# A change to a kernel

A Trainium2 kernel in raw Bass. Each change is traced through the code before it is run; then its result is given, and at the end why.

## The inputs

From the reference program:

~~~python
D_MODEL = 1024
BATCH = 1
SEQ = 512
DEPTH = 1
DEC_BATCH = 8
DEC_SEQ = 1
PAST_LEN = 4096
PAGE_SIZE = 128
FOX_HEADS = 8
FOX_HEAD_DIM = 64
FOX_WIDTH = FOX_HEADS * FOX_HEAD_DIM
Q_BLOCK = 128
FORGET_BIAS_INIT = 3.0
GDN_HEADS = 4
GDN_HEAD_DIM = 128
GDN_WIDTH = GDN_HEADS * GDN_HEAD_DIM
CONV_WIDTH = 4
CONV_CH = 3 * GDN_WIDTH
CHUNK = 64
D_FF = 2816
EPS = 1e-6
SPLIT_SIZES = (FOX_WIDTH, FOX_WIDTH, FOX_WIDTH, FOX_HEADS, CONV_CH, GDN_HEADS, GDN_HEADS, GDN_WIDTH, D_MODEL, D_MODEL)
P_IN = 3 * FOX_WIDTH + FOX_HEADS + CONV_CH + 2 * GDN_HEADS + GDN_WIDTH + 2 * D_MODEL
kernel_name = "fox_gdn_parallel_macaron_step"
~~~

The reference program's inputs, by name, type and shape:

~~~text
x_prompt: float32 [1, 512, 1024]
x_sample: float32 [8, 1, 1024]
cache_k: float32 [1, 320, 128, 8, 64]
cache_v: float32 [1, 320, 128, 8, 64]
cache_logf: float32 [1, 320, 128, 8]
state_gdn: float32 [1, 8, 4, 128, 128]
state_conv: float32 [1, 8, 3, 1536]
page_table: int32 [8, 32]
ffn1_norm_pre: float32 [1, 1024]
ffn1_w_gate: float32 [1, 1024, 2816]
ffn1_w_up: float32 [1, 1024, 2816]
ffn1_w_down: float32 [1, 2816, 1024]
ffn1_norm_post: float32 [1, 1024]
mix_norm_pre: float32 [1, 1024]
w_in: float32 [1, 1024, 5648]
fox_forget_bias: float32 [1, 8]
gdn_conv_w: float32 [1, 4, 1536]
gdn_dt_bias: float32 [1, 4]
gdn_a_log: float32 [1, 4]
gdn_out_norm: float32 [1, 128]
w_branch_fox: float32 [1, 512, 1024]
w_branch_gdn: float32 [1, 512, 1024]
w_out: float32 [1, 1024, 1024]
mix_norm_post: float32 [1, 1024]
ffn2_norm_pre: float32 [1, 1024]
ffn2_w_gate: float32 [1, 1024, 2816]
ffn2_w_up: float32 [1, 1024, 2816]
ffn2_w_down: float32 [1, 2816, 1024]
ffn2_norm_post: float32 [1, 1024]
~~~

## The kernel

This version passes the check below. Parts that the changes do not touch are left out, as marked.

~~~python
from contextlib import ExitStack
import numpy as np
import concourse.bass as bass
from concourse import mybir
F32 = mybir.dt.float32
F32R = mybir.dt.float32r
I32 = mybir.dt.int32
ALU = mybir.AluOpType
ACT = mybir.ActivationFunctionType
AX = mybir.AxisListType
P = 128
D = 1024
KD = D // P
SEQ = 512
NS = 8
T = SEQ + NS
# ... lines 17 to 25 left out
C = 64
NCH = SEQ // C
# ... lines 28 to 33 left out
Q0, K0, V0, CV0, Z0, NPROJ = 0, 4, 8, 12, 24, 28
# ... lines 35 to 37 left out
def program(nc, a):
    ctx = ExitStack()
    with ctx:
        start_of = {}
        def sb(name, shape, dt=F32, scope=ctx):
            start_of[name] = -(-nc.sbuf_base // 32) * 32
            return scope.enter_context(nc.sbuf_tensor(name, shape, dt))
        def over(name, shape, dt, tensor, skip=0):
            return nc.alloc_sbuf_tensor_at(name, shape, dt, offset=start_of[tensor] + 4 * skip)
        def sem(name):
            return ctx.enter_context(nc.semaphore(name))
# ... lines 49 to 55 left out
        psum = ctx.enter_context(nc.psum_tensor("psum", [P, 8, 512], F32))
# ... lines 57 to 77 left out
        def load_stream(eng, dram, blocks, n0, nk, first=True):
# ... lines 79 to 83 left out
        def split_high(act, n, u, nk, guard=True):
# ... lines 85 to 87 left out
            act.activation(w_high[:, u, 0:nk, :], w_raw[:, u, 0:nk, :], ACT.Copy).then_inc(high_done, 1)
        def split_low(dve, n, u, nk):
            dve.wait_ge(high_done, n + 1)
            dve.tensor_tensor(w_low[:, u, 0:nk, :], w_raw[:, u, 0:nk, :],
                              w_high[:, u, 0:nk, :].bitcast(F32), ALU.subtract).then_inc(low_done, 1)
# ... lines 93 to 134 left out
        def squares_dve(dve, k):
# ... lines 136 to 138 left out
            dve.tensor_tensor(h_f[:, 0, :], sq[:, 0, :] if k == 1 else h_f[:, 0, :], sq[:, k % 2, :],
                              ALU.add).then_inc(norm_sum, 2 if k == 1 else 1)
        def weighted_act(act, h_high, vcol, m0, n, r0, block_n):
            for k in range(KD):
# ... lines 143 to 151 left out
                act.activation(h_high[:, k, :], x[:, k, :], ACT.Copy, scale=vecs[:, vcol + k:vcol + k + 1]
# ... lines 153 to 228 left out
        def scaled_act(act, h_high, m0):
            for k in range(KD):
                act.wait_ge(h_ready, k + 1)
                act.activation(h_high[:, k, :], h_f[:, k % 2, :], ACT.Copy).then_inc(h_high_done, 1)
# ... lines 233 to 235 left out
        def residual_dve(dve, y, vcol, weight, n, r0):
            dve.wait_ge(norm_rec, n + 1)
            for k in range(KD):
# ... lines 239 to 243 left out
                dve.scalar_tensor_tensor(out=x[:, k, :], in0=res_tmp[:, k % 2, :], scalar=weight, in1=x[:, k, :],
                                         op0=ALU.mult, op1=ALU.add).then_inc(x_new, 1)
# ... lines 246 to 252 left out
        def residual_pool(pool, r0):
            for k in range(KD):
                pool.wait_ge(res_scaled, r0 + k + 1)
                pool.tensor_tensor(x[:, k, :], x[:, k, :], res_tmp[:, k % 2, :], ALU.add).then_inc(x_new, 1)
# ... lines 257 to 263 left out
        def ffn(which, w_gu, w_dn, v_pre, v_post, store, mixed=None):
# ... lines 265 to 271 left out
            with ExitStack() as scope:
# ... lines 273 to 313 left out
                def _(act):
# ... lines 315 to 324 left out
                    def high(m, u):
                        act.wait_ge(hid_f, m + (f0 + 1))
                        act.activation(a_high[:, ds(m) if not isinstance(m, int) else slice(m, m + 1), :],
                                       af[:, u:u + 1, :], ACT.Copy).then_inc(hid_high, 1)
# ... lines 329 to 342 left out
                    def down(m, tail=False):
                        for u in range(2):
# ... lines 345 to 354 left out
                            act.activation(dst, pair(u), ACT.Copy).then_inc(y_copied, 1)
# ... lines 356 to 363 left out
                def _(dve):
                    if which == 0:
                        split_low(dve, n0, 0, KD)
                        for k in range(KD):
                            weighted_low(dve, h_high, h_low, v_pre, m0, k)
                            if k == 0:
                                split_low(dve, n0 + 1, 1, KD)
                            else:
                                squares_dve(dve, k)
                    else:
                        for k in range(KD):
                            residual_scaled(dve, mixed, V_POSTM, norm_n - 1, r0 - KD, k)
                            if k == 1:
                                split_low(dve, n0 + 1, 1, KD)
# ... lines 378 to 381 left out
                    def body(m, tail=False):
                        for u in range(2):
# ... lines 384 to 386 left out
                            if begun:
                                split_low(dve, n0 + 2, 0, KD)
                                split_low(dve, n0 + 3, 1, KD)
# ... lines 390 to 395 left out
                            if not begun:
                                split_low(dve, m * 2 + (n0 + 2 * u + 2), 0, nk)
                                split_low(dve, m * 2 + (n0 + 2 * u + 3), 1, nk)
# ... lines 399 to 413 left out
                    def down(m, tail=False):
                        for u in range(2):
                            if not (tail and u == 1):
                                split_low(dve, m * 2 + (nb + 2 * u + 2), 0, NKD)
                                split_low(dve, m * 2 + (nb + 2 * u + 3), 1, NKD)
# ... lines 419 to 423 left out
                    if which == 0:
                        split_low(dve, nb + 2 * KD, 0, KD)
                        split_low(dve, nb + 2 * KD + 1, 1, KD)
# ... lines 427 to 465 left out
        def mixer():
            mix = ctx.enter_context(ExitStack())
            proj = sb("proj", [P, SLOTS, T], F32, mix)
            rows = sb("rows", [96, T], F32, mix)
            cum = sb("cum", [96, SEQ], F32, mix)
# ... lines 471 to 479 left out
            core(proj, rows, cum, h_high, h_low, fox_o, gdn_o, onew, zt, z_in)
# ... lines 481 to 483 left out
        def core(proj, rows, cum, h_high, h_low, fox_o, gdn_o, onew, zt, z_in):
            n0 = count["block"]
            norm_n, m0 = norms[0], hcount[0]
            NB = NPROJ + 16
            R, J = 2, 4
            NG = PAGES // 4
            NQ = SEQ // P
            NI = GH * NS
            tiles = [(h, i) for h in range(HEADS) for i in range(NQ)]
# ... lines 493 to 496 left out
            KP1 = NB - KEY1
# ... lines 498 to 512 left out
            lin_out = sem("block_out_taken")
# ... lines 514 to 519 left out
            small_dve = sem("small_vector_steps")
            small_act = sem("small_scalar_steps")
            stored = sem("proj_stored")
# ... lines 523 to 538 left out
            vb_done = sem("new_values_spread")
            nv_pe = sem("new_values_turned")
            scan_dve = sem("forget_sums")
            nbias = sem("sample_max_ready")
            p_exp = sem("sample_exp_done")
            p_sum = sem("sample_sum_steps")
            pt_pe = sem("prob_transposed")
            pt_act = sem("prob_copied")
            om_done = sem("sample_out_masked")
            so_pe = sem("sample_out_turned")
            so_copy = sem("sample_out_copied")
# ... lines 550 to 555 stand in the diff
            f_rec = sem("fox_sums_inverted")
            f_tok = sem("fox_out_scaled")
            fo_turn = sem("fox_out_turned")
            qz_done = sem("queries_apart")
            cr_zero = sem("forget_parts_cleared")
            cr_high = sem("forget_high_part")
            cr_low = sem("forget_low_part")
            sel_done = sem("selectors_rounded")
            gb_zero = sem("g_beta_cleared")
            ident_done = sem("identity_rounded")
            z_dve = sem("gated_steps")
# ... lines 567 to 600 left out
            p_act = sem("prep_scalar")
            p_dve = sem("prep_vector")
            p_raw = sem("prep_pairs")
            p_last = sem("prep_last")
# ... lines 605 to 622 left out
            with ExitStack() as scope:
# ... lines 624 to 634 left out
                coef = sb("coef", [96, 1], F32, scope)
# ... lines 636 to 639 left out
                gl = sb("g_last", [P, NCH], F32, scope)
                neg_g = sb("neg_g", [P, NQ, GH], F32, scope)
# ... lines 642 to 645 left out
                wz = over("small_z", [96, T], F32, "sq")
                wb = over("small_beta", [96, T], F32, "sq", T)
                wl = over("small_log", [96, T], F32, "root")
                wsum = over("small_sum", [96, T], F32, "factor")
# ... lines 650 to 678 left out
                cr = over("forget_parts", [P, SEQ], F32R, "rows")
# ... lines 680 to 686 left out
                lt = over("lower_t", [P, GH, SEQ], F32, "w_high")
# ... lines 688 to 691 left out
                tmp = over("gdn_tmp", [P, 4, SEQ], F32, "sq")
                KB, KBE, KH, DT = range(4)
                vtok = proj[:, V0:V0 + NQ, 0:SEQ]
# ... lines 695 to 701 left out
                def pr(t, p):
                    return t[:, p * P:(p + 1) * P]
                def pairs(t):
                    return t.rearrange("p (n k) -> p n k", n=NQ)
                def over_pairs(t):
                    return t.rearrange("p (o k) -> p o k", o=1).broadcast_to([P, NQ, P])
# ... lines 708 to 711 left out
                def _(sp):
# ... lines 713 to 760 left out
                    n_merge = n0 + NB
# ... lines 762 to 769 left out
                    sp.wait_ge(stored, 48)
                    for u in range(2):
                        sp.wait_ge(spilled[u], 16 * (NB - Z0) // 2)
                @block.gpsimd
                def _(pool):
# ... lines 775 to 787 left out
                    def keep(n):
                        pool.wait_ge(lin_out, n + 1)
# ... lines 790 to 800 left out
                    pool.wait_ge(small_dve, 8)
                    pool.dma_start(a["o_logf"], rows[0:HEADS, :]).then_inc(stored, 16)
                    pool.wait_ge(stored, 16)
                    pool.memset(cr[:, :].bitcast(F32), 0.0).then_inc(cr_zero, 1)
                    pool.wait_ge(tails, 9)
                    pool.dma_start(a["o_tail"], tail[:, :, :]).then_inc(stored, 16)
                    pool.wait_ge(lin_out, Z0)
                    pool.dma_start(a["o_proj"], proj[:, K0:V0 + 4, :]).then_inc(stored, 16)
                    pool.wait_ge(idx_done, 2)
                    for n in range(Z0, NB):
# ... lines 811 to 823 left out
                    pool.wait_ge(block_used, n0 + NB)
# ... lines 825 to 827 left out
                    def level_part(i):
                        if i >= 2:
                            pool.wait_ge(l_pe, GH + i - 1)
                        pool.tensor_tensor(pairs(lo_[i % 2][:, :]), pairs(lt[:, i % GH, :]), over_pairs(lev[:, 1 + i // GH, :]),
                                           ALU.mult).then_inc(l_mask, 1)
                    def gdn_step(kind, i):
                        if kind == "inverse" and i == 0:
                            pool.wait_ge(stored, 48)
# ... lines 836 to 841 left out
                        elif kind == "solve" and i == 0:
                            pool.wait_ge(p_dve, 9 * GH)
# ... lines 844 to 855 left out
                def _(act):
                    scaled_act(act, h_high, m0)
                    act.wait_ge(small_in, 32)
                    act.activation(w16_high[:, :, :], w16[:, :, :], ACT.Copy).then_inc(small_act, 1)
                    def block_out(n):
                        if n + 2 < NB:
# ... lines 862 to 864 left out
                        if n < Z0:
                            if n == 10:
                                act.wait_ge(small_dve, 8)
                            act.activation(halves(proj[:, slot_of(n), :]), pair(u), ACT.Copy).then_inc(lin_out, 1)
                        else:
# ... lines 870 to 872 left out
                            act.activation(halves(spill[:, u, :]), pair(u), func).then_inc(lin_out, 1)
                    def small_steps():
                        act.wait_ge(small_dve, 3)
                        act.activation(wl[:, :], wl[:, :], ACT.Exp).then_inc(small_act, 1)
                        act.activation(coef[:, :], vecs[0:96, V_ALOG:V_ALOG + 1], ACT.Exp).then_inc(small_act, 1)
                        act.activation(wb[64:96, :], wz[64:96, :], ACT.Exp, scale=-1.0).then_inc(small_act, 1)
                        act.wait_ge(small_act, 2)
                        act.activation(wl[:, :], wl[:, :], ACT.Ln, bias=1.0).then_inc(small_act, 1)
# ... lines 881 to 902 left out
                    def prob_copy(r, g):
                        act.wait_ge(pt_pe, NG * r + g + 1)
                        act.activation(sc[:, g * 512:(g + 1) * 512], psum[:, 3 if r else 4 + g % 2, :], ACT.Copy).then_inc(pt_act, 1)
                    for n in range(NB):
# ... lines 907 to 911 left out
                        if n == 9:
                            act.wait_ge(fin, 32)
                            act.activation(sel[:, :, :], sel_raw[:, :, :], ACT.Copy)
                            act.activation(causal[:, :], causal_raw[:, :], ACT.Copy).then_inc(sel_done, 1)
# ... lines 916 to 947 left out
                        if n == 20:
# ... lines 949 to 953 left out
                            act.wait_ge(small_dve, 8)
                            act.activation(erow[32:64, :], rows[32:64, new], ACT.Exp).then_inc(decay_new, 1)
# ... lines 956 to 959 left out
                                prob_exp(0, g)
                        if n == 22:
                            prob_exp(0, 6)
                            prob_exp(0, 7)
                            new_exp(0)
                        if n in (24, 25):
                            for c in range(2 * n - 40, 2 * n - 38):
                                conv_silu(c)
                    act.wait_ge(s_stored, 32)
                    act.activation(ident_r[:, :], ident[:, :], ACT.Copy).then_inc(ident_done, 1)
# ... lines 970 to 975 stand in the diff
                        act.wait_ge(spilled[u], 16 * (NB - Z0) // 2)
                    def gdn_step(kind, i):
                        if kind == "spread":
                            act.wait_ge(p_bc, i + 1)
                            if i:
                                act.wait_ge(p_dve, 9 * i)
                            act.activation(eg[:, :], psum[:, 5, :], ACT.Exp).then_inc(p_act, 1)
                            act.wait_ge(p_neg, 2)
                            for p in range(NQ):
# ... lines 985 to 991 stand in the diff
                                act.wait_ge(p_turn, 3 * i + n + 1)
                                act.activation(dst[:, i, :], psum[:, (7, 5, 6)[n], :], ACT.Copy).then_inc(p_tok, 1)
                        elif kind == "inverse":
                            act.wait_ge(l_pe, i + 1)
                            act.activation(dm[:, i, :], psum[:, 5 + i % 3, :], ACT.Copy).then_inc(l_act, 1)
                        elif kind == "level" and i < HL:
                            act.wait_ge(l_pe, GH + i + 1)
                            if i >= GH:
                                act.wait_ge(w_pe, i - GH + 1)
                            act.activation(tmp[:, i % GH, :], psum[:, 5, :], ACT.Copy).then_inc(l_act, 1)
                        elif kind == "solve":
                            act.wait_ge(w_pe, HL + i + 1)
                            act.activation(vbt[:, i, :], psum[:, 6, :], ACT.Copy).then_inc(w_act, 1)
                            act.activation(dm[:, i, :], psum[:, 7, :], ACT.Copy).then_inc(w_act, 1)
                        elif kind == "update" and i % 2:
                            p = i // 2
                            act.wait_ge(c_out, p + 1)
                            act.activation(cv[:, 0:GH, p * P:(p + 1) * P], psum[:, 7, :].rearrange("p (h k) -> p h k", h=GH),
                                           ACT.Copy).then_inc(c_copy, 1)
# ... lines 1011 to 1017 left out
                    def turned(t):
# ... lines 1019 to 1022 left out
                        act.activation(prt[:, t % 2, 0:S], psum[:, t % 2, 0:S], ACT.Copy).then_inc(ft_copy, 1)
                    def out(c):
                        act.wait_ge(fo_turn, c + 1)
                        act.activation(fox_high[:, c, 0:SEQ], psum[:, 2, :], ACT.Copy).then_inc(fo_high, 1)
# ... lines 1027 to 1030 left out
                    for t in range(N + 2):
# ... lines 1032 to 1065 left out
                        if t == N + 1:
                            act.wait_ge(so_copy, R)
                            act.activation(fox_high[:, :, SEQ:T], so[:, :, :], ACT.Copy).then_inc(so_copy, 1)
                            for h in range(GH):
                                act.wait_ge(z_dve, h + 1)
                                act.activation(gdn_high[:, h, :], cv[:, h, :], ACT.Copy).then_inc(z_high, 1)
                    out(3)
                @block.vector
                def _(dve):
                    scaled_dve(dve, V_PREM, h_high, h_low, norm_n, m0)
                    dve.wait_ge(ptb_loaded, 16 * 9)
                    for r in range(R):
                        dve.scalar_tensor_tensor(out=idx[:, r, :], in0=ptb[:, r, :], scalar=float(HEADS),
                                                 in1=hrow[:, :].broadcast_to([P, PAGES]), op0=ALU.mult,
                                                 op1=ALU.add).then_inc(idx_done, 1)
                    dve.wait_ge(small_act, 1)
                    dve.tensor_tensor(w16_low[:, :, :], w16[:, :, :], w16_high[:, :, :].bitcast(F32),
                                      ALU.subtract).then_inc(small_dve, 1)
                    split_low(dve, n0 + 2, 0, KD)
                    split_low(dve, n0 + 3, 1, KD)
                    dve.wait_ge(small_pe, 1)
                    dve.wait_ge(h_low_done, m0 + KD)
                    dve.tensor_scalar(halves(wz[:, :]), psum[0:96, 4:6, 0:HT], vecs[0:96, V_BIAS:V_BIAS + 1],
                                      vecs[0:96, V_SIGN:V_SIGN + 1], ALU.add, ALU.mult).then_inc(small_dve, 1)
                    dve.wait_ge(small_dve, 2)
                    dve.scalar_tensor_tensor(out=wl[:, :], in0=wz[:, :], scalar=-1.0, in1=wz[:, :],
# ... lines 1092 to 1109 stand in the diff
                            dve.wait_ge(kv_used, PAGES)
                        for c in range(4):
                            for u in range(2):
# ... lines 1113 to 1118 stand in the diff
                    def forgets(r):
                        dve.wait_ge(nf_taken, 1)
                        if r:
                            dve.wait_ge(kv_used, 2 * PAGES)
                        dve.tensor_copy(sc[:, 0:1], st[:, r, FN:FN + 1]).then_inc(scan_dve, 1)
                        dve.wait_ge(lf_loaded, 16 * PAGES * (r + 1))
                        dve.wait_ge(scan_dve, 2 * r + 1)
                        dve.tensor_tensor_scan(sc[:, 0:PAGES * P], ones[:, 0:1].broadcast_to([P, PAGES * P]),
                                               sc[:, 0:PAGES * P], 0.0, ALU.mult, ALU.add).then_inc(scan_dve, 1)
                    def forget_parts():
                        dve.wait_ge(cr_zero, 1)
                        dve.tensor_scalar(cr[0:8, :], cum[0:8, :], -DH ** 0.5, None, ALU.mult).then_inc(cr_high, 1)
                        dve.wait_ge(cr_high, 1)
                        dve.scalar_tensor_tensor(out=cr[32:40, :], in0=cum[0:8, :], scalar=-DH ** 0.5,
                                                 in1=cr[0:8, :].bitcast(F32), op0=ALU.mult,
                                                 op1=ALU.subtract).then_inc(cr_low, 1)
                    def take_scores(r, g):
# ... lines 1136 to 1138 left out
                        dve.scalar_tensor_tensor(out=sc[:, at], in0=psum[:, key_bank[r][g], :], scalar=DH ** -0.5,
                                                 in1=sc[:, at], op0=ALU.mult, op1=ALU.add).then_inc(sc_dve, 1)
# ... lines 1141 to 1156 left out
                    def values_spread(r):
                        dve.wait_ge(lin_out, Z0)
# ... lines 1159 to 1165 left out
                    def probs_sum(r):
                        dve.wait_ge(p_exp, (NG + 1) * (r + 1))
                        dve.tensor_reduce(st[:, r, RI:RI + 1], st[:, r, RS:RS + NG], AX.X, ALU.add).then_inc(p_sum, 1)
                        dve.wait_ge(p_sum, 3 * r + 1)
                        dve.tensor_tensor(st[:, r, RI:RI + 1], st[:, r, RI:RI + 1], st[:, r, PN:PN + 1],
                                          ALU.add).then_inc(p_sum, 1)
                        dve.wait_ge(p_sum, 3 * r + 2)
                        dve.reciprocal(st[:, r, RI:RI + 1], st[:, r, RI:RI + 1]).then_inc(p_sum, 1)
                    def masked(r):
# ... lines 1175 to 1181 left out
                        dve.tensor_tensor(om_r[:, :], om_r[:, :], psum[:, 4 if r else 6, :], ALU.add).then_inc(om_done, 1)
# ... lines 1183 to 1190 left out
                    def conv(c):
                        src, dst = proj[:, CV0 + 1 + c, :], proj[:, CV0 + c, :]
                        dve.wait_ge(lin_out, 5 + c)
# ... lines 1194 to 1200 left out
                        for d in range(1, 4):
                            dve.wait_ge(cs, 4 * c + d)
                            dve.scalar_tensor_tensor(out=dst[:, d:SEQ], in0=src[:, 0:SEQ - d], scalar=w[:, 3 - d:4 - d],
                                                     in1=dst[:, d:SEQ], op0=ALU.mult, op1=ALU.add).then_inc(cs, 1)
                    def conv_new():
                        wv = vecs[:, V_CONV:V_CONV + 48].rearrange("p (n i) -> p n i", i=4)
                        dve.wait_ge(lin_out, 16)
# ... lines 1208 to 1212 left out
                        for i in range(3):
# ... lines 1214 to 1217 left out
                            dve.tensor_tensor(cnew[:, :, :], cnew[:, :, :], tap[:, :, :], ALU.add).then_inc(c_new, 1)
# ... lines 1219 to 1240 left out
                    def new_deltas():
# ... lines 1242 to 1255 left out
                        dve.tensor_tensor(onew[:, :], sm[:, T1, :], sm[:, T2, :], ALU.add).then_inc(g_dve, 1)
# ... lines 1257 to 1265 left out
                        dve.wait_ge(g_dve, 13)
                        dve.wait_ge(l_dve, 8)
                        delta_rows(0)
                        delta_rows(1)
                    def new_states(g):
                        dve.wait_ge(g_pe, 4 + g)
                        for i in range(4):
                            n = 4 * g + i
                            ins = dve.scalar_tensor_tensor(out=s0[:, n, :], in0=s0[:, n, :], scalar=sm[:, EGS, n:n + 1],
                                                           in1=psum[:, 7, i * P:(i + 1) * P], op0=ALU.mult, op1=ALU.add)
# ... lines 1276 to 1285 stand in the diff
                        if n == 8:
                            forgets(0)
                            take_scores(0, 0)
                            take_scores(0, 1)
                        if 8 < n <= 20 and n % 2 == 1 and n > KEY0 + 4:
                            take_scores(0, (n - KEY0 - 1) // 2)
                        if n == 10:
                            forget_parts()
                        if 9 <= n < 21:
                            if n == 20:
                                new_score(0)
# ... lines 1297 to 1310 left out
                        if n == 22:
                            queries(1)
# ... lines 1313 to 1336 left out
                    dve.wait_ge(p_neg, 1)
                    dve.tensor_scalar(neg_g[:, :, :], psum[:, 7, 0:NQ * GH].rearrange("p (n h) -> p n h", h=GH),
                                      -1.0, None, ALU.mult).then_inc(p_neg, 1)
                    def queries_apart(c):
                        if c:
                            dve.wait_ge(fs_pe, 8 * c)
                        q = proj[64:128, Q0 + c, 0:SEQ]
                        dve.tensor_copy(qz[64:128, :], q).then_inc(qz_done, 1)
                        dve.wait_ge(qz_done, 2 * c + 2)
                        dve.memset(q, 0.0).then_inc(qz_done, 1)
# ... lines 1347 to 1361 stand in the diff
                        dve.tensor_reduce(stat[:, t, 0:1], psum[:, t % 2, 0:S], AX.X, ALU.max).then_inc(f_neg, 1)
                        dve.wait_ge(f_neg, 2 * t + 1)
                        dve.tensor_scalar(stat[:, t, 0:1], stat[:, t, 0:1], -DH ** -0.5, None,
                                          ALU.mult).then_inc(f_neg, 1)
                    def inverted(t):
                        dve.wait_ge(f_exp, t + 1)
                        dve.reciprocal(stat[:, t, 2:3], stat[:, t, 1:2]).then_inc(f_rec, 1)
                    def out_scaled(t):
                        h, i = tiles[t]
                        at = slice(i * P + DH * (h % 2), i * P + DH * (h % 2) + DH)
# ... lines 1372 to 1375 left out
                        dve.tensor_scalar(otok[:, at], psum[:, 2, at], stat[:, t, 2:3], None, ALU.mult).then_inc(f_tok, 1)
                    def low(c):
                        dve.wait_ge(fo_high, c + 1)
                        dve.tensor_tensor(fox_low[:, c, 0:SEQ], psum[:, 2, :], fox_high[:, c, 0:SEQ].bitcast(F32),
                                          ALU.subtract).then_inc(fo_low, 1)
                    def gdn_step(kind, i):
                        if kind == "spread":
                            k, v = cv[:, 4 + i, 0:SEQ], cv[:, 8 + i, 0:SEQ]
                            dve.wait_ge(p_bc, i + 1)
                            if i:
# ... lines 1386 to 1402 stand in the diff
                            dve.wait_ge(p_act, 3 * i + 3)
# ... lines 1404 to 1410 stand in the diff
                            dve.wait_ge(p_dve, 9 * i + 7)
                            dve.tensor_tensor(pairs(e_t[:, i, :]), pairs(lt[:, i, :]), over_pairs(lev[:, 0, :]),
                                              ALU.mult).then_inc(p_dve, 1)
                            dve.wait_ge(p_dve, 9 * i + 9)
                            dve.tensor_tensor(pairs(e_t[:, i, :]), over_pairs(ident[:, :]), pairs(e_t[:, i, :]),
                                              ALU.subtract).then_inc(l_upd, 1)
                        elif kind == "level" and i:
                            n, h = i - 1, (i - 1) % GH
                            dve.wait_ge(w_pe, n + 1)
                            if n < HL - GH:
# ... lines 1421 to 1425 left out
                        elif kind == "state":
                            p, r = i // 2, C * (i % 2)
# ... lines 1428 to 1430 left out
                            rest = vbt[r:r + C, :, p * P:(p + 1) * P]
                            dve.tensor_tensor(rest, rest, psum[r:r + C, 5, :].rearrange("p (h k) -> p h k", h=GH),
                                              ALU.subtract).then_inc(c_dve, 1)
                        elif kind == "update":
                            dve.wait_ge(c_pe, 2 * i + 2)
                            for h in range(GH):
                                ins = dve.scalar_tensor_tensor(out=S[:, h, :], in0=S[:, h, :], scalar=egl[:, h, i:i + 1],
                                                               in1=psum[:, 6, h * P:(h + 1) * P], op0=ALU.mult, op1=ALU.add)
# ... lines 1439 to 1479 left out
                def _(pe):
                    def products(n):
                        u = n % 2
                        if n >= 2:
                            pe.wait_ge(lin_out, n - 1)
                        block_products(pe, n + n0, u, range(KD), u, h_high, h_low, 0, True, True,
                                       by_chunk=(h_low_done, m0) if n == 0 else None)
                    def small_products():
                        pe.wait_ge(small_dve, 1)
# ... lines 1489 to 1496 left out
                    def new_forgets():
                        pe.wait_ge(small_dve, 8)
                        for r in range(R):
                            for j in range(J):
                                mm = pe.matmul(psum[32 * j:32 * j + 32, 7, r:r + 1], ident[0:8, 0:32],
                                               rows[0:8, SEQ + J * r + j:SEQ + J * r + j + 1], start=True, stop=True)
                        mm.then_inc(nf_pe, 1)
                    def new_score(r):
                        pe.wait_ge(qbd_done, 8 * r + 9)
                        pe.wait_ge(lin_out, 20)
# ... lines 1507 to 1514 left out
                                               stop=(c == 3))
                        mm.then_inc(ns_pe, 1)
                    def key_pair(r, k):
                        g, u = k // 2, 2 * (k % 2)
                        if u == 0:
                            pe.wait_ge(qbd_done, 8 * r + 9)
                            if g in bank_before[r]:
                                pe.wait_ge(sc_dve, NG * r + bank_before[r][g] + 1)
                            elif r and g < 2:
                                pe.wait_ge(pt_act, NG - 1 + g)
# ... lines 1525 to 1531 stand in the diff
                        for c in range(4):
                            for j in range(J):
                                mm = pe.matmul(psum[32 * j:32 * j + 32, key_bank[r][g], u * P:(u + 2) * P]
                                               .rearrange("p (a k) -> p a k", a=2), qbd[:, c, j, :],
                                               ring[:, u:u + 2, j, c * P:(c + 1) * P], start=(c == 0), stop=(c == 3))
                        mm.then_inc(kv_used, 2)
                    def turn(r, g):
                        pe.wait_ge(p_exp, (NG + 1) * r + g + 1 + (r if g else 0))
                        if r and g:
                            pe.wait_ge(pt_act, NG * r + g)
# ... lines 1542 to 1593 left out
                    def new_spread():
# ... lines 1595 to 1599 left out
                        for h in range(GH):
                            pe.matmul(psum[:, 7, NS * h:NS * h + NS], sel[32:36, h, :].bitcast(F32), erow[32:36, :],
                                      start=True, stop=True)
                            pe.matmul(psum[:, 4, NS * h:NS * h + NS], sel[64:68, h, :].bitcast(F32), rows[64:68, new],
# ... lines 1604 to 1623 left out
                    for n in range(NB):
# ... lines 1625 to 1656 left out
                        if n >= KEY1:
                            key_pair(1, n - KEY1)
                    pe.wait_ge(ns_taken, 2)
                    for p in range(NQ):
                        mm = pe.matmul(psum[:, 7, GH * p:GH * p + GH], cum[32:36, p * P:(p + 1) * P],
                                       ident[32:36, 32:36], start=True, stop=True)
                    mm.then_inc(p_neg, 1)
                    pe.wait_ge(lin_out, NB)
                    for b in range(NQ):
                        for c in range(4):
# ... lines 1667 to 1673 stand in the diff
                        S = (i + 1) * P
                        if t == 0:
                            pe.wait_ge(cr_low, 1)
                            pe.wait_ge(sel_done, 1)
                            pe.wait_ge(ident_done, 1)
                        if t % 8 == 0:
                            pe.wait_ge(qz_done, 2 * c + 3)
                        if t >= 2:
                            pe.wait_ge(ft_copy, t - 1)
                        bank = psum[:, t % 2, :]
                        q = qz[:, :] if h % 2 else proj[:, Q0 + c, 0:SEQ]
                        pe.matmul(bank[:, 0:S], pr(q, i), proj[:, K0 + c, 0:S], start=True, stop=False)
# ... lines 1686 to 1695 left out
                    def values(t):
# ... lines 1697 to 1703 left out
                        for j in range(i + 1):
                            mm = pe.matmul(psum[:, 2, at:at + DH], prt[:, t % 2, j * P:(j + 1) * P],
                                           vtok[:, j, h * DH:(h + 1) * DH], start=(j == 0), stop=(j == i))
                        mm.then_inc(fo_pe, 1)
                    def out_turned(c):
                        pe.wait_ge(f_tok, 8 * c + 8)
                        for i in range(NQ):
                            mm = pe.transpose(pr(psum[:, 2, :], i), pr(otok[:, :], i), ident[:, :])
                        mm.then_inc(fo_turn, 1)
                    def gdn_step(kind, i):
                        if kind == "spread":
                            if i == 0:
                                pe.wait_ge(sc_dve, NG + 3)
                                pe.wait_ge(p_neg, 2)
                                pe.wait_ge(parts_high, 2)
                                pe.wait_ge(parts_low, 2)
                            else:
                                pe.wait_ge(p_tok, 3 * i)
                            pe.matmul(psum[:, 5, :], sel[:, i, :], gbr[:, 0, :], start=True, stop=True)
                            pe.matmul(psum[:, 6, :], sel[:, i, :], gbr[:, 0, :], start=True, stop=False)
# ... lines 1724 to 1734 stand in the diff
                        elif kind == "turn":
                            pe.wait_ge(p_dve, 9 * i + 8)
                            for n, src in enumerate((cv[:, 8 + i, 0:SEQ], tmp[:, KBE, :], tmp[:, KH, :])):
                                for p in range(NQ):
                                    mm = pe.transpose(pr(psum[:, (7, 5, 6)[n], :], p), pr(src, p), ident[:, :])
                                mm.then_inc(p_turn, 1)
                        elif kind == "inverse":
                            pe.wait_ge(l_upd, i + 1)
                            pe.wait_ge(p_tok, 3 * GH)
                            if i == 3:
                                pe.wait_ge(l_act, 1)
                            for p in range(NQ):
                                mm = pe.transpose(pr(psum[:, 5 + i % 3, :], p), pr(e_t[:, i, :], p), ident[:, :])
                            mm.then_inc(l_pe, 1)
                        elif kind == "level":
                            if i < HL:
# ... lines 1751 to 1755 left out
                                for p in range(NQ):
                                    mm = pe.matmul(pr(psum[:, 5, :], p), pr(lo_[i % 2][:, :], p), pr(dm[:, h, :], p),
                                                   start=True, stop=True)
                                mm.then_inc(l_pe, 1)
                            if i:
# ... lines 1761 to 1764 left out
                                if n < HL - GH:
                                    for p in range(NQ):
                                        pe.matmul(pr(psum[:, 6, :], p), pr(e_t[:, h, :], p), pr(tmp[:, h, :], p),
                                                  start=True, stop=True)
                                for p in range(NQ):
                                    mm = pe.matmul(pr(psum[:, 7, :], p), pr(tmp[:, h, :], p), pr(e_t[:, h, :], p),
                                                   start=True, stop=True)
                                mm.then_inc(w_pe, 1)
                        elif kind == "solve":
# ... lines 1774 to 1776 left out
                            for p in range(NQ):
                                pe.matmul(pr(psum[:, 6, :], p), pr(e_t[:, i, :], p), pr(vbt[:, i, :], p), start=True, stop=True)
                            for p in range(NQ):
                                mm = pe.matmul(pr(psum[:, 7, :], p), pr(kbt[:, i, :], p), pr(e_t[:, i, :], p),
                                               start=True, stop=True)
                            mm.then_inc(w_pe, 1)
                        elif kind == "state":
                            p, r = i // 2, C * (i % 2)
                            tok = slice(i * C, (i + 1) * C)
# ... lines 1786 to 1788 left out
                            for h in range(GH):
                                mm = pe.matmul(pr(psum[:, 5, :], h), pr(dm[:, h, :], p), S[:, h, :], start=True, stop=True)
# ... lines 1791 to 1793 left out
                            for h in range(GH):
                                pe.matmul(psum[:, 7, h * P + r:h * P + r + C], S[:, h, :], cv[:, h, tok],
                                          start=(i % 2 == 0 and h == 0), stop=False, skip_group_check=True)
                        elif kind == "update":
                            p, r = i // 2, C * (i % 2)
                            pe.wait_ge(c_dve, 2 * i + 2)
                            for h in range(GH):
                                mm = pe.matmul(psum[:, 6, h * P:(h + 1) * P], kht[r:r + C, h, p * P:(p + 1) * P],
                                               vbt[r:r + C, h, p * P:(p + 1) * P], start=True, stop=True)
# ... lines 1803 to 1849 left out
            count["block"] += NB
            norms[0] += 1
            hcount[0] += KD
        def merge(fox_o, gdn_o, x_back):
# ... lines 1854 to 1863 left out
            with ExitStack() as scope:
# ... lines 1865 to 1885 left out
                def _(act):
                    split_high(act, n0, 0, KD)
                    split_high(act, n0 + 1, 1, KD)
                    for m in range(KD):
                        split_high(act, n0 + 2 + m, m % 2, KD)
                        act.wait_ge(m_dve, 3 * m + 3)
                        act.activation(mg_high[:, m, :], mf[:, m % 2, 0, :], ACT.Copy).then_inc(m_high, 1)
                    act.preload_act_table(ACT.Ln)
                    for m in range(KD):
# ... lines 1895 to 1898 left out
                        act.activation(halves(y[:, m, :]), pair(m % 2), ACT.Copy).then_inc(y_out, 1)
                    factor_act(act, norm_n)
                @block.vector
                def _(dve):
                    split_low(dve, n0, 0, KD)
                    split_low(dve, n0 + 1, 1, KD)
                    for m in range(KD):
                        split_low(dve, n0 + 2 + m, m % 2, KD)
# ... lines 1907 to 1916 left out
                        dve.tensor_tensor(mf[:, m % 2, 0, :], mf[:, m % 2, 0, :], mf[:, m % 2, 1, :],
                                          ALU.add).then_inc(m_dve, 1)
# ... lines 1919 to 1921 left out
                    for m in range(KD - 1):
                        split_low(dve, nb + 2 + m, m % 2, KD)
# ... lines 1924 to 1961 left out
def layout(i):
# ... lines 1963 to 1971 left out
    qkv, fa, cv, al, be, z, ga, gb = (w[:, 0:at[2]], w[:, at[2]:at[3]], w[:, at[3]:at[4]], w[:, at[4]:at[5]],
                                      w[:, at[5]:at[6]], w[:, at[6]:at[7]], w[:, at[7]:at[8]], w[:, at[8]:at[9]])
    out["w_proj"] = blocks_of(np.concatenate([qkv[:, 0:512], cv, qkv[:, 512:], z, ga, gb], 1), KD)
# ... lines 1975 to 2009 left out
    out["chunk_mask"] = np.where((r <= c) & (r // C == c // C), 0.0, NEG).astype(f)
# ... lines 2011 to 2014 left out
    out["chunk_start"] = np.where(at < 32, 1.0, np.where(at < 64, tok % C != 0, 0.0)).astype(f)
# ... lines 2016 to 2021 left out
def kernel(**inputs):
# ... lines 2023 to 2034 left out
    pr = r["o_proj"].transpose(2, 1, 0).reshape(T, 8 * P)
    k, v = pr[:, 0:512], pr[:, 512:1024]
# ... lines 2037 to 2045 left out
~~~

## The check

Each version is built for the chip and then run in the instruction-level simulator with its race detector on. The run must end, and the outputs must be finite and agree with the reference within bounds. A version can fail by a data race, a semaphore race, a deadlock, NaN or inf, wrong values, a read of memory that it has not written, or a refusal by the build. The simulator fills memory that was never written with NaN and refuses most reads of bytes that still belong to an earlier tile.

## Change 1, to the kernel above

~~~diff
--- before.py
+++ after.py
@@ -550,6 +550,7 @@
             fin = sem("fox_constants_loaded")
             vt_pe = sem("fox_values_turned")
             vt_copy = sem("fox_values_copied")
+            vt_first = sem("fox_first_values_copied")
             fs_pe = sem("fox_scores")
             f_neg = sem("fox_max_ready")
             f_exp = sem("fox_exp_done")
@@ -970,6 +971,10 @@
                     act.wait_ge(gb_zero, 1)
                     act.activation(gbr[32:36, 0, :], cum[32:36, :], ACT.Copy)
                     act.activation(gbr[64:68, 1, :], cum[64:68, :], ACT.Copy).then_inc(parts_high, 1)
+                    act.wait_ge(stored, 48)
+                    act.wait_ge(vt_pe, NQ)
+                    for b in range(NQ // 2):
+                        act.activation(vtok[:, b, :], psum[:, b, :], ACT.Copy).then_inc(vt_first, 1)
                     act.wait_ge(levels_in, 32)
                     act.activation(mask_r[:, :], mask[:, :], ACT.Copy).then_inc(parts_high, 1)
                     for u in range(2):
@@ -985,7 +990,7 @@
                                 ins = act.activation(pr(tmp[:, DT, :], p), pr(psum[:, 6, :], p), ACT.Exp,
                                                      bias=neg_g[:, p, i:i + 1])
                             ins.then_inc(p_act, 1)
-                            act.wait_ge(p_dve, 9 * i + 1)
+                            act.wait_ge(p_dve, 9 * i + 3)
                             act.activation(el[:, :], el[:, :], ACT.Exp).then_inc(p_act, 1)
                         elif kind == "turn":
                             for n, dst in enumerate((vbt, kbt, kht)):
@@ -1092,18 +1097,6 @@
                                              op0=ALU.mult, op1=ALU.min).then_inc(small_dve, 1)
                     split_low(dve, n0 + 4, 0, KD)
                     split_low(dve, n0 + 5, 1, KD)
-                    dve.wait_ge(small_act, 5)
-                    dve.scalar_tensor_tensor(out=wsum[:, :], in0=wz[:, :], scalar=0.0, in1=wl[:, :],
-                                             op0=ALU.max, op1=ALU.add).then_inc(small_dve, 1)
-                    dve.tensor_scalar(wb[64:96, :], wb[64:96, :], 1.0, None, ALU.add).then_inc(small_dve, 1)
-                    dve.wait_ge(small_dve, 4)
-                    dve.tensor_scalar(rows[0:64, :], wsum[0:64, :], coef[0:64, 0:1], -1.0, ALU.mult,
-                                      ALU.mult).then_inc(small_dve, 1)
-                    dve.wait_ge(small_dve, 5)
-                    dve.reciprocal(rows[64:96, :], wb[64:96, :]).then_inc(small_dve, 1)
-                    dve.wait_ge(small_dve, 7)
-                    dve.tensor_tensor_scan(cum[:, :], starts[:, :], rows[:, 0:SEQ], 0.0, ALU.mult,
-                                           ALU.add).then_inc(small_dve, 1)
                     def queries(r):
                         dve.wait_ge(qbd_done, 8 * r + 1)
                         if r:
@@ -1113,6 +1106,21 @@
                                 dve.tensor_copy(qbd[64 * u:64 * u + 64, c, :, 2 * c + u],
                                                 proj[64 * u:64 * u + 64, Q0 + c, SEQ + J * r:SEQ + J * r + J]
                                                 ).then_inc(qbd_done, 1)
+                    dve.wait_ge(lin_out, Q0 + 4)
+                    queries(0)
+                    dve.wait_ge(small_act, 5)
+                    dve.scalar_tensor_tensor(out=wsum[:, :], in0=wz[:, :], scalar=0.0, in1=wl[:, :],
+                                             op0=ALU.max, op1=ALU.add).then_inc(small_dve, 1)
+                    dve.tensor_scalar(wb[64:96, :], wb[64:96, :], 1.0, None, ALU.add).then_inc(small_dve, 1)
+                    dve.wait_ge(small_dve, 4)
+                    dve.tensor_scalar(rows[0:64, :], wsum[0:64, :], coef[0:64, 0:1], -1.0, ALU.mult,
+                                      ALU.mult).then_inc(small_dve, 1)
+                    split_low(dve, n0 + 6, 0, KD)
+                    dve.wait_ge(small_dve, 5)
+                    dve.reciprocal(rows[64:96, :], wb[64:96, :]).then_inc(small_dve, 1)
+                    dve.wait_ge(small_dve, 7)
+                    dve.tensor_tensor_scan(cum[:, :], starts[:, :], rows[:, 0:SEQ], 0.0, ALU.mult,
+                                           ALU.add).then_inc(small_dve, 1)
                     def new_forgets():
                         dve.wait_ge(nf_pe, 1)
                         dve.tensor_copy(st[:, :, FN], psum[:, 7, 0:R]).then_inc(nf_taken, 1)
@@ -1276,10 +1284,8 @@
                         ins.then_inc(g_new, 1)
                         if g + 2 < 8:
                             delta_rows(g + 2)
-                    dve.wait_ge(lin_out, Q0 + 4)
-                    queries(0)
                     for n in range(4, NB):
-                        if n + 2 < NB:
+                        if 4 < n < NB - 2:
                             split_low(dve, n0 + 2 + n, n % 2, KD)
                         if n == 7:
                             new_forgets()
@@ -1347,15 +1353,15 @@
                     dve.wait_ge(block_used, n0 + NB)
                     dve.memset(qz[0:64, :], 0.0).then_inc(qz_done, 1)
                     queries_apart(0)
+                    dve.wait_ge(stored, 48)
+                    dve.wait_ge(vt_pe, NQ)
+                    for b in range(NQ // 2, NQ):
+                        dve.tensor_copy(vtok[:, b, :], psum[:, b, :]).then_inc(vt_copy, 1)
                     dve.wait_ge(parts_high, 1)
                     dve.tensor_tensor(gbr[0:4, 0, :], cum[32:36, :], gbr[32:36, 0, :].bitcast(F32),
                                       ALU.subtract).then_inc(parts_low, 1)
                     dve.tensor_tensor(gbr[0:4, 1, :], cum[64:68, :], gbr[64:68, 1, :].bitcast(F32),
                                       ALU.subtract).then_inc(parts_low, 1)
-                    dve.wait_ge(stored, 48)
-                    dve.wait_ge(vt_pe, NQ)
-                    for b in range(NQ):
-                        dve.tensor_copy(vtok[:, b, :], psum[:, b, :]).then_inc(vt_copy, 1)
                     def peak(t):
                         S = (tiles[t][1] + 1) * P
                         dve.wait_ge(fs_pe, t + 1)
@@ -1386,17 +1392,17 @@
                                 dve.wait_ge(p_turn, 3 * i)
                                 dve.wait_ge(p_dve, 9 * i)
                             gb = psum[:, 5, :].rearrange("p (n c) -> p n c", c=C)
+                            dve.tensor_tensor(tmp[:, KB, :], k, psum[:, 7, :], ALU.mult).then_inc(p_dve, 1)
+                            dve.tensor_tensor(v, v, psum[:, 7, :], ALU.mult).then_inc(p_dve, 1)
                             dve.wait_ge(p_act, 3 * i + 1)
+                            dve.tensor_copy(gl[:, :], gb[:, :, C - 1]).then_inc(p_last, 1)
                             dve.tensor_copy(egl[:, i, :], eg[:, :].rearrange("p (n c) -> p n c", c=C)[:, :, C - 1]
                                             ).then_inc(p_last, 1)
-                            dve.tensor_copy(gl[:, :], gb[:, :, C - 1]).then_inc(p_last, 1)
-                            dve.wait_ge(p_last, 2 * i + 2)
+                            dve.wait_ge(p_last, 2 * i + 1)
                             dve.tensor_tensor(el[:, :].rearrange("p (n c) -> p n c", c=C),
                                               gl[:, :].rearrange("p (n o) -> p n o", o=1).broadcast_to([P, NCH, C]), gb,
                                               ALU.subtract).then_inc(p_dve, 1)
-                            dve.tensor_tensor(v, v, psum[:, 7, :], ALU.mult).then_inc(p_dve, 1)
-                            dve.tensor_tensor(tmp[:, KB, :], k, psum[:, 7, :], ALU.mult).then_inc(p_dve, 1)
-                            dve.wait_ge(p_dve, 9 * i + 3)
+                            dve.wait_ge(p_dve, 9 * i + 1)
                             dve.tensor_tensor(tmp[:, KBE, :], tmp[:, KB, :], eg[:, :], ALU.mult).then_inc(p_dve, 1)
                         elif kind == "raw":
                             k, q = cv[:, 4 + i, 0:SEQ], cv[:, i, 0:SEQ]
@@ -1404,7 +1410,7 @@
                             dve.tensor_tensor(tmp[:, KH, :], k, el[:, :], ALU.mult).then_inc(p_dve, 1)
                             dve.wait_ge(p_raw, i + 1)
                             dve.tensor_tensor(q, q, eg[:, :], ALU.mult).then_inc(p_dve, 1)
-                            dve.tensor_tensor(lt[:, i, :], psum[:, 5, :], tmp[:, DT, :], ALU.mult).then_inc(p_dve, 1)
+                            dve.tensor_tensor(lt[:, i, :], psum[:, 7, :], tmp[:, DT, :], ALU.mult).then_inc(p_dve, 1)
                             dve.tensor_tensor(at[:, i, :], psum[:, 6, :], tmp[:, DT, :], ALU.mult).then_inc(p_dve, 1)
                             dve.wait_ge(levels_in, 32)
                             dve.wait_ge(conv_out, 16)
@@ -1525,7 +1531,8 @@
                             elif r and g == 2:
                                 pe.wait_ge(om_done, 2)
                             elif r:
-                                pe.wait_ge(vt_copy, NQ)
+                                pe.wait_ge(vt_first, NQ // 2)
+                                pe.wait_ge(vt_copy, NQ // 2)
                         s = 2 * PAGES * r + 4 * g
                         for v in (u, u + 1):
                             pe.wait_ge(kv_loaded[v], 16 * s + 64)
@@ -1667,7 +1674,8 @@
                             mm = pe.transpose(psum[:, b, c * P:(c + 1) * P],
                                               proj[:, V0 + c, b * P:(b + 1) * P], ident[:, :])
                         mm.then_inc(vt_pe, 1)
-                    pe.wait_ge(vt_copy, NQ)
+                    pe.wait_ge(vt_first, NQ // 2)
+                    pe.wait_ge(vt_copy, NQ // 2)
                     def scores(t):
                         h, i = tiles[t]
                         c = h // 2
@@ -1724,11 +1732,11 @@
                             pe.matmul(pairs(psum[:, 6, :]), ident_r[:, :], over_pairs(mask_r[:, :]), start=False, stop=True)
                             pe.matmul(psum[:, 7, :], sel[:, i, :], gbr[:, 1, :], start=True, stop=True).then_inc(p_bc, 1)
                         elif kind == "raw":
-                            pe.wait_ge(p_dve, 9 * i + 3)
-                            pe.wait_ge(p_act, 3 * i + 2)
+                            pe.wait_ge(p_dve, 9 * i + 2)
                             k = cv[:, 4 + i, 0:SEQ]
                             for p in range(NQ):
-                                pe.matmul(pr(psum[:, 5, :], p), pr(k, p), pr(tmp[:, KB, :], p), start=True, stop=True)
+                                pe.matmul(pr(psum[:, 7, :], p), pr(k, p), pr(tmp[:, KB, :], p), start=True, stop=True)
+                            pe.wait_ge(p_act, 3 * i + 2)
                             for p in range(NQ):
                                 mm = pe.matmul(pr(psum[:, 6, :], p), pr(k, p), pr(cv[:, i, 0:SEQ], p), start=True, stop=True)
                             mm.then_inc(p_raw, 1)
~~~

### Trace

1. Hunks in order.
   - New semaphore `vt_first`.
   - ACT: after the `gbr` copies, waits on `stored` 48 and `vt_pe` 4, then copies PSUM banks 0 and 1 into `vtok[:, 0..1]`.
   - ACT spread: the wait before `el` Exp goes from `9*i+1` to `9*i+3`.
   - DVE: the wsum/wb/rows/reciprocal/scan chain moves below `queries(0)`, and `split_low(n0 + 6, 0)` goes into its middle. The loop's split runs for `4 < n < NB - 2`.
   - DVE: the `vtok` copies cover banks 2 and 3 only and precede the `gbr` low parts.
   - DVE spread: order becomes KB, v, gl, egl, el, KBE, with new `p_last` and `p_dve` waits.
   - DVE raw: `lt` reads bank 7 instead of 5.
   - PE: the `vt_copy` waits in `key_pair` and before `scores` become `vt_first` 2 plus `vt_copy` 2.
   - PE raw: k·KB goes to bank 7 after `p_dve` 9i+2. The `p_act` 3i+2 wait moves before the bank 6 products.

2. The value copies. The transposes read `proj[:, V0 + c, b*P...]` for every c while `vtok[:, b, :]` overwrites slot V0+b, so one finished b is not enough. Both engines wait for `vt_pe` 4, which comes once per b, so all reads are over. The DMA reader of these slots is `o_proj`. `stored` gets 16 from each of `o_logf`, `o_tail` and `o_proj`, and 48 is their full sum, so the DMA has landed. ACT reads banks 0 and 1 while DVE reads 2 and 3. The Trainium skill's PSUM page forbids two engines in one bank and quadrant at once; these banks are disjoint.

3. Are the counts reachable? ACT gives `vt_first` 2 and DVE gives `vt_copy` 2, and both printed PE waits ask for exactly 2 and 2. A wait for `vt_copy` 4 on an unshown line would hang, but none is printed. `scores(0)` writes bank 0 only after both waits, and `values` reads `vtok` later on that same PE queue.

4. Can ACT's new wait close a cycle? `vt_pe` comes after PE's `ns_taken` 2 and `lin_out` NB, plus `mm.then_inc(p_neg, 1)`, which is not a wait. ACT has issued all block outputs by then. The DVE increments that PE needs come before DVE's own `vt_pe` wait. Pool's third store needs `small_dve` 8, `cr_zero`'s predecessor `stored` 16, `tails` 9 and `lin_out` Z0, none of which follows `vt_first`. DVE needs `parts_high` 1 only after its copies, and ACT raises that before its own new waits. `mask_r` gives `parts_high` 2 later; PE asks for it in spread 0, after vt. No cycle appears.

5. The early DVE order. Before `queries(0)`, DVE has split n0+2 to n0+5, with n0 and n0+1 split earlier. `lin_out` 4 needs blocks 0 to 3, whose low parts exist. ACT may sit in `small_steps` on `small_dve` 3: w16_low is 1, wz is 2, wl is 3, all still above the moved code. `small_act` 5 is w16, wl Exp, coef, wb, Ln, and none of these needs `small_dve` 4 or more. The printed ACT waits for 8 are at n == 10 and n == 20, beyond `lin_out` 4.

6. Does `queries(0)` depend on the later chain through `qbd_done` 1? The clearing line is not printed. In Pool's printed part after `small_dve` 8 there is no `qbd` memset, though lines 811 to 823 are not shown. Its eight copies still bring the count to 9, as `new_score` and `key_pair` ask. It reads Q slots 0 to 3 after `lin_out` 4. Nothing shown makes it wait on the moved chain.

7. `split_low(dve, n0 + 6, 0, KD)` waits for `high_done` n0+7. ACT's high split of n0+6 falls in `block_out(4)` by its `n + 2 < NB` test, and needs slot 0 free after block n0+4. That block's low part was split already; PE's `products(4)` waits for `lin_out` 3. Could PE be parked in `new_forgets` on `small_dve` 8 before block 4? Its call site is not printed. DVE's counterpart runs at n == 7, which points to a later place without proving it. This stays a small residual risk.

8. Split coverage: the old loop gave n0+6 at n=4 up to n0+NB-1 at n=NB-3. The new loop starts at n=5 with n0+7, slot 1, and ends at n=NB-3. With the explicit n0+6 in slot 0, each block is split once and `low_done` stays in order.

9. Chain counts: wsum 4, wb 5, rows[0:64] 6, reciprocal 7, scan 8. The waits 4, 5 and 7 still cover wsum for rows, wb for reciprocal, and all rows for the scan. The split between them touches other buffers and another semaphore.

10. Spread, i=0. p_dve: KB 1, v 2, el 3, KBE 4; then raw KH 5, q 6, lt 7, at 8, e_t 9. ACT needs el, and 9i+3 is el. KBE reads KB and waits for 9i+1, while `eg` is covered by `p_act` 3i+1. The gl copy gives `p_last` 2i+1 and the el subtract waits for exactly that. egl reads `eg` after `p_act` 3i+1 too. For i=2 the values are 19, 20, 21, 22 and `p_last` 5, 6: consistent.

11. KB and v now run before `p_act` 3i+1. Is `cv` ready at i=0? For the `v` slots, ACT's `conv_silu` calls precede mask_r, whose `parts_high` 2 PE awaits before `p_bc`; ACT is strict FIFO, and DVE waits for `p_bc` 1; the `k` slots are last written by DVE itself, which has waited for `l_dve` 8. For i ≥ 1, overwriting tmp KB needs raw(i-1) finished: `p_turn` 3i and `p_dve` 9i are both waited for. The bytes of `sq` once held wz, whose readers ended with the small chain long before; the users in between are declared on lines not printed.

12. Bank 7. The beta row sits there until KB and v have read it; PE writes k·KB after `p_dve` 9i+2, the count of v. KB itself is 9i+1, so the operand is written. DVE has finished with bank 7, and ACT at that moment reads banks 5 and 6. `lt` reads it after `p_raw` i+1, raised by a later matmul; the TensorE page says matmuls complete in order. The turn's v transpose writes bank 7 only after `p_dve` 9i+8, with lt at 7. The next spread waits for `p_tok` 3(i+1), so ACT's copy is over.

13. Banks 6 and 5. Bank 6 products wait for `p_act` 3i+2, the DT Exp that reads bank 6. `at` reads it as step 8, before turn. Bank 5's readers are the eg Exp, gl and el; the next writer is turn after 9i+8, which covers el at 9i+3 and, through KH's `p_act` 3i+3 wait, ACT's part. At i=3 the waits are 35 against a final 36, reachable. ACT waiting for 9i+3 creates no cycle, since el needs only `p_act` 3i+1 and PE's raw needs only 3i+2, both earlier in ACT's queue.

14. Reused temporaries: `gl` is rewritten at i+1 after `p_dve` 9(i+1); `el` is rewritten after KH read it; `eg` is rewritten by ACT after `p_dve` 9i. All close with the i-guards.

15. Weighing: no fault was found in the printed lines. The riskiest new access is PE's write to bank 7 in raw, closed by `pe.wait_ge(p_dve, 9 * i + 2)`. The leftover doubt is a hang through unshown call sites around `qbd_done`, `new_forgets` or a leftover `vt_copy` count. The forecast is that the version passes.

Verdict before the run: it passes the check (chance of passing: 88 in 100).

### Result

The version passed the check. It also gave the right result on a Trainium2 chip.

## Why change 1 passed

A near version failed with a data race:

~~~text
PsumBankConflict: PSUM bank conflict (core 0): PE WRITE(psum) and the earlier DVE READ(psum) both use PSUM bank 5, partitions 0-31, and nothing orders them: the earlier instruction is DVE instruction #432 and engine PE is only synchronized with DVE instructions through #428.
Prior Instruction I-4307 : DVE TensorTensor wait:S[prep_last]>=1 out=[dt.float32@exp_left_1640_set:[[512, 128], [1, 512]]] in=[dt.float32@g_last_set:[[8, 128], [1, 8], [0, 64]], dt.float32@psum_set+2560:[[4096, 128], [1, 512]]] op=AluOpType.subtract  update:S[prep_vector]++1
[cut]
~~~

From that version to this one:

~~~diff
--- before.py
+++ after.py
@@ -1411,5 +1411,5 @@
                             dve.wait_ge(p_raw, i + 1)
                             dve.tensor_tensor(q, q, eg[:, :], ALU.mult).then_inc(p_dve, 1)
-                            dve.tensor_tensor(lt[:, i, :], psum[:, 5, :], tmp[:, DT, :], ALU.mult).then_inc(p_dve, 1)
+                            dve.tensor_tensor(lt[:, i, :], psum[:, 7, :], tmp[:, DT, :], ALU.mult).then_inc(p_dve, 1)
                             dve.tensor_tensor(at[:, i, :], psum[:, 6, :], tmp[:, DT, :], ALU.mult).then_inc(p_dve, 1)
                             dve.wait_ge(levels_in, 32)
@@ -1733,9 +1733,9 @@
                             pe.matmul(psum[:, 7, :], sel[:, i, :], gbr[:, 1, :], start=True, stop=True).then_inc(p_bc, 1)
                         elif kind == "raw":
-                            pe.wait_ge(p_dve, 9 * i + 1)
-                            pe.wait_ge(p_act, 3 * i + 2)
+                            pe.wait_ge(p_dve, 9 * i + 2)
                             k = cv[:, 4 + i, 0:SEQ]
                             for p in range(NQ):
-                                pe.matmul(pr(psum[:, 5, :], p), pr(k, p), pr(tmp[:, KB, :], p), start=True, stop=True)
+                                pe.matmul(pr(psum[:, 7, :], p), pr(k, p), pr(tmp[:, KB, :], p), start=True, stop=True)
+                            pe.wait_ge(p_act, 3 * i + 2)
                             for p in range(NQ):
                                 mm = pe.matmul(pr(psum[:, 6, :], p), pr(k, p), pr(cv[:, i, 0:SEQ], p), start=True, stop=True)
~~~

The tightest spot is PE's early write of the k·KB product in "raw". DVE still has several readers of the spread banks in flight there. In this version the product goes to bank 7, whose only DVE readers before that write are KB (`p_dve` 9i+1) and `v` (9i+2). `pe.wait_ge(p_dve, 9 * i + 2)` covers both. Bank 5 is next written in "turn", after `p_dve` 9i+8, past the `el` subtract at 9i+3.

The near version waited for 9i+1 and `p_act` 3i+2, then wrote bank 5. Its message names DVE #432, a subtract into `exp_left` with `wait:S[prep_last]>=1` and input `psum_set+2560`, which is 5 × 512, bank 5. That is `el` at i = 0. PE was synchronized only through #428. Counting back over egl, gl and `v` gives KB, the increment to 1. The `p_act` wait shows only that ACT's Exp instructions finished, not DVE's subtract.

The kernel before the change also wrote bank 5, but waited for 9i+3 when the subtract was 9i+1, so that wait covered it.

The rule comes from the message (nothing orders two engines on one bank) and from the Trainium skill's PSUM page, which wants semaphore guards by bank and quadrant.

The trace in hindsight. The forecast was right. Steps 12 and 13 decided it: bank 7 is released at 9i+2, and bank 5 is not rewritten before 9i+8. The counts of step 10 recompute as KB 1, `v` 2, `el` 3, KBE 4, ending at 9 per head. Step 8 also holds: NB is 44, so the new loop splits for n = 5 to 41, blocks n0+7 to n0+43, with n0+6 split separately. Steps 6 and 7 rested on left-out lines, the `qbd_done` clear and PE's call to `new_forgets`; step 3 on the absence of an unseen `vt_copy` wait. The run settles these: it ended, with no hang.

To carry over. When a consumer's wait is lowered so that it can start earlier, list every other engine's reader of the PSUM bank it writes and check that the new count includes the last of them, not only the producer of its operand.
